# A change to a kernel

A Trainium2 kernel in raw Bass. Each change is traced through the code before it is run; then its result is given, and at the end why.

## The inputs

From the reference program:

~~~python
D_MODEL = 1024
BATCH = 1
SEQ = 256
DEPTH = 1
GRID_W = 64
CTX_LEN = 256
EPS = 1e-6
DN_HEADS = 4
DN_DK = 128
DN_DV = 128
DN_KEY = DN_HEADS * DN_DK
DN_VAL = DN_HEADS * DN_DV
DN_CONV = 3
CHUNK = 64
SC_WIDTH = 512
SC_CONV = 3
FN_GROUPS = 4
FN_GROUP_DIM = 128
FN_WIDTH = FN_GROUPS * FN_GROUP_DIM
N_BRANCH = 3
D_FF = ((8 * D_MODEL // 3 + 255) // 256) * 256
IN_SIZES = (2 * DN_KEY + DN_VAL, DN_VAL, 4 * DN_HEADS, 3 * SC_WIDTH, FN_WIDTH)
N_IN = 2 * DN_KEY + DN_VAL + DN_VAL + 4 * DN_HEADS + 3 * SC_WIDTH + FN_WIDTH
DEPTH_2 = 2
HEAD_DIM = 64
ROPE_BASE = 10000.0
CHUNK_2 = 128
D_RET = D_MODEL // 2
D_MLSTM = D_MODEL // 2
H_RET = D_RET // HEAD_DIM
H_MLSTM = D_MLSTM // HEAD_DIM
CONV_W = 3
AB_IN = 4 * D_RET + 4 * D_MLSTM + 4 * H_MLSTM
AB_SPLITS = tuple(int(s) for s in np.cumsum([D_RET] * 4 + [D_MLSTM] * 4))
H_ATTN = D_MODEL // HEAD_DIM
H_KV = 4
GQA_G = H_ATTN // H_KV
WINDOW = 128
BLK = 128
ATTN_IN = D_MODEL + 2 * H_KV * HEAD_DIM
def setup_inputs(seed=0):
    out = dict(first_inputs(seed))
    for name, value in second_inputs(seed + 1).items():
        if name != "x":
            out[name + "_2"] = value
    return out
def setup_inputs(seed=0):
    import zlib
    import numpy as np
    out = dict(_drawn_inputs(seed))
    spreads = {}
    factors = {'ctx': 12.032,
     'c_ctx': 20.693,
     'norm1_g': 6.198,
     'dn_a_log': 2.978,
     'dn_onorm_g': 35.307,
     'b_gate': 8.0,
     'norm2_g': 8.0,
     'final_g': 2.683,
     'norm_w_2': 5.555,
     'ret_norm_w_2': 8.0,
     'mlstm_conv_b_2': 64.0,
     'mlstm_norm_w_2': 46.26,
     'attn_q_norm_w_2': 21.458,
     'attn_k_norm_w_2': 8.0,
     'attn_sink_2': 8.0}
    for name, (base, spread) in spreads.items():
        noise = np.random.default_rng([zlib.crc32(name.encode()), seed]).standard_normal(out[name].shape)
        drawn = base * np.exp(spread * noise) if base else spread * noise
        out[name] = jnp.asarray(drawn.astype(out[name].dtype))
    for name, factor in factors.items():
        out[name] = (out[name] * factor).astype(out[name].dtype)
    return out
~~~

## The kernel

This version passes the check below. Parts that the changes do not touch are left out, as marked.

~~~python
import numpy as np
import concourse.bass as bass
import concourse.mybir as mybir
F32 = mybir.dt.float32
F32R = mybir.dt.float32r
ALU = mybir.AluOpType
ACT = mybir.ActivationFunctionType
AX = mybir.AxisListType
P = 128
D = 1024
KD = D // P
L = 256
T = 2 * L
# ... lines 14 to 18 left out
BANKS = 8
# ... lines 20 to 24 left out
MODS_FIRST = 9
EPS = 1e-6
# ... lines 27 to 38 left out
    at, n = {}, 0
    for name, w in parts:
        at[name] = (n, n + w)
# ... lines 42 to 51 left out
ALL_POOL = ("z", "scc", "sx", "sb", "fn", "mg", "mv", "mo")
def make_plan():
    tile, chunks, entries, entry_of, fences = {}, [], [], {}, []
    def add(*key):
        tile[key] = len(tile)
# ... lines 57 to 62 left out
    def entry(words, keys):
# ... lines 64 to 68 left out
        by = 1 if keys[0][0] in ALL_POOL else len(entries) % 2
        nth = sum(e["by"] == by for e in entries) + 1
        entries.append({"chunk": len(chunks) - 1, "off": off, "words": words, "by": by, "nth": nth})
    def split(name, i, keys, words=KD * P):
# ... lines 73 to 94 left out
    mods = [0]
    def mod(count=1):
        for _ in range(count):
            n = mods[0]
            if n < MODS:
                chunk("mod", n)
                direct([("modrow", n)])
            if 0 < n <= MODS:
                add("modcol", n - 1)
# ... lines 104 to 109 stand in the diff
                norm(early)
# ... lines 111 to 126 stand in the diff
    split("w_ba", 0, [("ba", 0)])
    for j in range(6, 16):
# ... lines 129 to 150 left out
        two = (2 * s, 2 * s + 1)
# ... lines 152 to 196 left out
        split("w_o", j, [("wo", 2 * j), ("wo", 2 * j + 1)])
    norm("a2")
# ... lines 199 to 205 stand in the diff
        split("w_ab", j, [(what, i), (what, i + 1)])
    for i in range(4):
# ... lines 208 to 266 left out
        split("w_abo", j, [("abo", 2 * j), ("abo", 2 * j + 1)])
    norm("b2")
# ... lines 269 to 275 stand in the diff
        add("akss", i)
    for i in range(2):
# ... lines 278 to 309 left out
def build(nc, dram, out):
# ... lines 311 to 313 left out
    words = [0]
    def sb(name, shape, at=None, dt=F32):
        n = int(np.prod(shape[1:]))
        start = words[0] if at is None else at
        assert start + n <= limit, (name, start + n, limit)
        if at is None:
            words[0] += n
        return nc.alloc_sbuf_tensor_at(name, list(shape), dt, offset=base + 4 * start)
# ... lines 322 to 326 left out
    phase_at = words[0]
    c1 = sb("const_1", [P, NC1])
    words[0] = phase_at + max(NC1, NC2)
    modrow_at = words[0]
    modrow = sb("modrow", [P, 2, 256])
    mods = sb("mods", [P, 3, 48, 2])
    coef = sb("coef", [P, 6, KD, 2])
    tiny_at = words[0]
# ... lines 335 to 341 stand in the diff
    h_hi = sb("h_hi", [P, KD, T], dt=F32R)
    h_lo = sb("h_lo", [P, KD, T], dt=F32R)
    arena = words[0]
# ... lines 345 to 347 left out
    def CA(name):
        a, b = CALL[name]
        return call[:, a:b]
    def K1(name):
        a, b = C1[name]
        return c1[:, a:b]
    ident = CA("ident")
    sqh = sb("sqh", [P, KD, T], h_at)
    sqh2 = sb("sqh2", [P, KD, T], arena)
    hraw = sb("hraw", [P, 4, T], arena + 16384)
# ... lines 358 to 362 left out
    a2 = arena + 12288
# ... lines 364 to 398 left out
    c2 = sb("const_2", [P, NC2], phase_at)
# ... lines 400 to 411 left out
    qd = sb("qd", [P, 2, 4, P], arena + 5120)
# ... lines 413 to 419 stand in the diff
    cb2 = sb("cb2", [P, 3, 520], arena + 18432)
# ... lines 421 to 453 left out
    ps = nc.alloc_psum_tensor("ps", [P, BANKS, 512], F32)
    psum_full = nc.alloc_semaphore("psum_full")
    bank_free = [nc.alloc_semaphore(f"bank_free{i}") for i in range(BANKS)]
# ... lines 457 to 463 left out
    def sem(name):
        if name not in named:
            named[name] = nc.alloc_semaphore(name)
        return named[name]
    def full(eng, *key):
        eng.wait_ge(psum_full, tile[key] + 1)
    def evacuated(eng, *key):
        eng.wait_ge(bank_free[tile[key] % BANKS], tile[key] // BANKS + 1)
    def bank(*key):
        return ps[:, tile[key] % BANKS, :]
    def free(ins, *key):
        ins.then_inc(bank_free[tile[key] % BANKS], 1)
    def chunk_landed(eng, n):
        eng.wait_ge(landed[n % RAW], 16 * (n // RAW + 1))
    def entry_split(eng, e):
        eng.wait_ge(lo_ready[entries[e]["by"]], entries[e]["nth"])
# ... lines 480 to 493 left out
        def link(ins):
            own[who] += 1
            ins.then_inc(s, 1)
            eng.wait_ge(s, own[who])
# ... lines 498 to 502 left out
    def softplus_act(act, link, name, r, midway=None):
        act.wait_ge(sem(name + "_x"), 1)
        link(nc.scalar.activation(r[:, 1, :], r[:, 0, :], ACT.Abs))
        nc.scalar.activation(r[:, 1, :], r[:, 1, :], ACT.Exp, scale=-1.0).then_inc(sem(name + "_e"), 1)
# ... lines 507 to 510 left out
    def softplus_dve(dve, link, name, r, tmp):
        V = nc.vector
# ... lines 513 to 517 left out
        link(V.reciprocal(tmp, tmp))
# ... lines 519 to 522 left out
    def scan_dve(dve, src, dst, op, start, done):
        V = nc.vector
        for d in range(2):
            rr = slice(32 * d, 32 * d + 32)
            turn = 1 if d == 0 else -1
            for c in range(NC):
                tk = slice(CH * c, CH * c + CH)
                ins = V.tensor_tensor_scan(dst[rr, tk][:, ::turn], CA("ones")[rr, :], src[rr, tk][:, ::turn], start,
                                           ALU.mult, op)
# ... lines 532 to 537 stand in the diff
    def _(sp):
        sp.dma_start(small[:, 0:NSMALL], dram["small"]).then_inc(sem("small_in"), 16)
        sp.dma_start(call[:], dram["const_all"]).then_inc(sem("small_in"), 16)
        sp.dma_start(res_c[:], dram["ctx"]).then_inc(sem("x_in"), 16)
        sp.dma_start(res_l[:], dram["x"]).then_inc(sem("x_in"), 16)
        for n, ch in enumerate(chunks):
            if n >= RAW:
                old = chunks[n - RAW]
                if old["last"] is not None:
                    sp.wait_ge(psum_full, old["last"] + 1)
                for e in old["entries"]:
                    entry_split(sp, e)
            src = dram[ch["name"]][ch["i"]]
            sp.dma_start(raw[n % RAW][:, 0:src.shape[1]], src).then_inc(landed[n % RAW], 16)
            if n == MODS_FIRST + 4:
                sp.dma_start(c1[:], dram["const_1"]).then_inc(sem("c1_in"), 16)
            if (ch["name"], ch["i"]) == ("ffn_in0", 0):
                full(sp, "ydn", KD - 1)
                sp.dma_start(res_c[:], dram["ctx_2"]).then_inc(sem("ctx2_in"), 16)
                sp.dma_start(c2[:], dram["const_2"]).then_inc(sem("ctx2_in"), 16)
            if (ch["name"], ch["i"]) == ("w_at", 0):
                full(sp, "fo1", 3 * KD - 1)
                sp.dma_start(window[:], dram["window"]).then_inc(sem("window_in"), 16)
        evacuated(sp, "fo2", 3 * KD - 1)
        sp.dma_start(out, res_l[:]).then_inc(sem("stored"), 16)
        sp.wait_ge(sem("stored"), 16)
    @block.gpsimd
    def _(pool):
        link = linker(pool, "pool", pool_own)
# ... lines 567 to 569 left out
                nc.gpsimd.tensor_tensor(wl[e % SPLIT][:, 0:entries[e]["words"]], part(e),
                                        wh[e % SPLIT][:, 0:entries[e]["words"]].bitcast(F32),
                                        ALU.subtract).then_inc(lo_ready[1], 1)
# ... lines 573 to 608 left out
    def _(pe):
# ... lines 610 to 612 left out
        def begin(*key):
            t = tile[key]
            assert t == nexts[0], (key, t, nexts[0])
            nexts[0] += 1
            if t >= BANKS:
                pe.wait_ge(bank_free[t % BANKS], t // BANKS)
            return ps[:, t % BANKS, :]
        def close(ins):
            ins.then_inc(psum_full, 1)
# ... lines 622 to 629 left out
        def dense(key, xh, xl, nk, cols, before=None):
# ... lines 631 to 663 left out
        def hdense(key, cols, first=None):
# ... lines 665 to 667 left out
        modn = [0]
        def mod_one():
# ... lines 670 to 673 left out
            if n < MODS:
                w = slot("mod", n)
                b = begin("modrow", n)
                for k in range(KD):
                    j = k % 4
                    o = SMALL["cvec"][0] + 16 * min(n // 24, 1) + 2 * k
                    ins = nc.tensor.matmul(b[32 * j:32 * j + 32, 0:256], small[:, o:o + 32],
                                           w[:, 256 * k:256 * k + 256], start=(k < 4), stop=(k >= 4),
                                           skip_group_check=True)
# ... lines 683 to 688 left out
                                           start=True, stop=True)
                close(ins)
# ... lines 691 to 715 stand in the diff
                entry_split(pe, e)
            bs = [begin(*key) for key in keys]
# ... lines 718 to 729 left out
        def ffn(nm, norm_name, halves, early=None, after=None):
            cols = slice(T - L * halves, T)
# ... lines 732 to 755 stand in the diff
            hdense(("qkv", m), ALL)
            if m % 2:
# ... lines 758 to 760 left out
        for what in ("z", "scc", "sx", "sb", "fn"):
            for i in range(4):
                hdense((what, i), LAT)
                if i % 2:
                    if what != "z":
                        pe.wait_ge(sem("l2_sq"), m + 1)
                        close(nc.tensor.matmul(begin("l2", m), CA("ones"), sqr[:, m % 2, :], start=True, stop=True))
# ... lines 768 to 800 left out
        for br, (gate, y, src) in enumerate((("g1", "ysc", scy), ("g2", "yfn", fy))):
# ... lines 802 to 885 left out
                    ins = nc.tensor.matmul(b[near, 64 * i:64 * i + 64], B["A"][far, d, i, near],
                                           B["TT"][far, d, i, far], start=True, stop=True)
# ... lines 888 to 942 left out
        for i in range(2):
            pe.wait_ge(sem("o_sq"), i + 1)
            b = begin("oss", i)
            close(nc.tensor.matmul(b, CA("mean_128"), vbf(i), start=True, stop=True))
# ... lines 947 to 955 left out
        mod(2)
# ... lines 957 to 965 stand in the diff
        for what, src, x in (("rswq", "rq", lq), ("rswk", "rk", lk)):
            for i in range(4):
                evacuated(pe, src, i)
                b = begin(what, i)
                close(nc.tensor.matmul(b[:, 0:L], K2("swap"), x[:, i, L:T], start=True, stop=True))
        def turn(what, src):
            for c in range(NC):
                b = begin(what, c)
                for i in range(4):
                    ins = nc.tensor.transpose(b[:, P * i:P * i + P], src[:, i, CH * c:CH * c + CH], ident)
# ... lines 976 to 1048 left out
        for s in range(NC):
            cc = chunk_of(s)
# ... lines 1051 to 1087 left out
            if s < 3:
                for d, c in enumerate(cc):
# ... lines 1090 to 1096 left out
        for i in range(4):
            mod((2, 0, 1, 0)[i])
            pe.wait_ge(sem("msq"), i + 1)
            close(nc.tensor.matmul(begin("mss", i), CA("mean_64"), msq[:, i % 2, :], start=True, stop=True))
        mod()
# ... lines 1102 to 1110 stand in the diff
            pe.wait_ge(sem("k_sq"), i + 1)
            close(nc.tensor.matmul(begin("akss", i), CA("mean_64"), asq[:, i, :], start=True, stop=True))
# ... lines 1113 to 1115 left out
        def query_sums(i):
            pe.wait_ge(sem("q_sq"), i + 1)
            b = begin("aqss", i)
            for qt in range(2):
                ins = nc.tensor.matmul(b[:, 2 * qt:2 * qt + 2], asq[:, i % 2, P * qt:P * qt + P],
                                       CA("mean_64")[:, 0:P:64], start=True, stop=True)
# ... lines 1122 to 1131 left out
        for u in range(-1, 16 + 2):
# ... lines 1133 to 1143 left out
            if 1 <= u <= 16:
                pe.wait_ge(sem("p_ready"), u)
                for hf in range(2):
                    b = begin("pt", u - 1, hf)
                    for c in range(NC):
                        ins = nc.tensor.transpose(b[:, P * c:P * c + P], sc3[:, (u - 1) % 3, hf, P * c:P * c + P],
                                                  ident)
# ... lines 1151 to 1161 left out
                close(ins)
        for m in range(KD):
# ... lines 1164 to 1170 stand in the diff
        link = linker(act, "act", act_own)
        A = nc.scalar.activation
        eps = S("eps")
        modn = [0]
        def hi(e):
# ... lines 1176 to 1180 left out
            A(wh[e % SPLIT][:, 0:x["words"]], part(e), ACT.Copy).then_inc(hi_ready, 1)
        ahead = splitter(hi)
        def mod(count=1):
            for _ in range(count):
                n = modn[0]
                modn[0] += 1
                if n < MODS:
                    full(act, "modrow", n)
                    free(A(modrow[:, n % 2, :], bank("modrow", n)[:, 0:256], ACT.Copy), "modrow", n)
        def square(name, k, nm_res, dst=sqh):
# ... lines 1191 to 1203 stand in the diff
                    evacuated(act, *of(k))
                    square(name, k, nm_res, dst)
        def shift(name, nidx, nm_res):
            lay, sec = nidx // 2, 3 * (nidx % 2)
            for k in range(KD):
                act.wait_ge(sem(name + "_mul"), k + 1)
                for r, cc in nm_res:
                    v = 0 if r is res_l else 1
                    ins = A(h_hi[:, k, cc], hraw[:, k % 4, cc], ACT.Identity,
                            bias=mods[:, lay, 8 * sec + k, v:v + 1])
                ins.then_inc(sem(name + "_hi"), 1)
        def decay(d, n):
            if d + n == 0:
                act.wait_ge(sem("ctx2_in"), 32)
            if n < 8:
                A((Wd if d == 0 else Wb)[:, 4 * (n % 2) + n // 2, :], K2("dist_f" if d == 0 else "dist_b"), ACT.Exp,
                  scale=S("lgb")[:, 8 * d + n:8 * d + n + 1])
            else:
                A(QD[:, d, n - 8, :], K2("pos_f" if d == 0 else "pos_b"), ACT.Exp,
                  scale=S("lgp")[:, 2 * (n - 8) + d:2 * (n - 8) + d + 1])
        CT, LT = (res_c, slice(0, L)), (res_l, slice(L, T))
        def final_squares(k):
            A(sqh[:, k, L:T], res_l[:, k, :], ACT.Square)
            A(sqh[:, k, 0:L], res_l[:, k, :], ACT.Square, scale=S("fing")[:, k:k + 1]).then_inc(sem("b1_sq"), 1)
        def ffn(nm, halves, early=None, after=None):
            c0 = T - L * halves
            for g, (k0, nk) in enumerate(GROUPS):
# ... lines 1231 to 1238 stand in the diff
                        if j >= 4:
                            act.wait_ge(sem("g_split" + nm), j - 3)
                        free(A(sil[:, j % 4, c0:T], bank("fa" + nm, j)[:, c0:T], ACT.Silu), "fa" + nm, j)
                        ahead("fb" + nm, j)
                        mod(sprinkled(nm, j))
                    if j > k0:
                        i = j - 1
                        evacuated(act, "fb" + nm, i)
                        A(gh[:, i - k0, c0:T], sil[:, i % 4, c0:T], ACT.Copy).then_inc(sem("g_hi" + nm), 1)
                for m in range(KD):
                    ahead("fo" + nm, KD * g + m, depth=min(SPLIT, KD * (3 - g) + 2 - m))
                    if nm == "0" and g < 2 and m < 6:
                        decay(g, 2 * m)
                        decay(g, 2 * m + 1)
                    if g == 2 and after == "c1":
                        behind(after, m, lambda k: ("fo" + nm, 2 * KD + k), (CT, LT))
                    if g == 2 and after == "b1":
                        for k in ((m - 2,) if m < KD - 1 else (m - 2, m - 1, m)):
                            if k >= 0:
                                evacuated(act, "fo0", 2 * KD + k)
                                final_squares(k)
# ... lines 1260 to 1266 stand in the diff
        shift("a1", 0, (CT, LT))
        act.wait_ge(sem("cb_zero"), 1)
        for m in range(13):
            if m < 12:
# ... lines 1271 to 1274 left out
                A(cb[:, m % 3, 1:1 + L], bank("qkv", m)[:, 0:L], ACT.Copy)
                free(A(cb[:, m % 3, L + 2:L + 2 + 4 * (GRID + 1)].rearrange("p (r w) -> p r w", r=4)[:, :, 0:GRID],
                       bank("qkv", m)[:, L:T].rearrange("p (r w) -> p r w", r=4), ACT.Copy), "qkv", m)
# ... lines 1278 to 1289 left out
        A(rows[0:64, 0, :], bank("ba", 0)[0:64, :], ACT.Identity, bias=S("dtb")[0:64, :]).then_inc(sem("dsp_x"), 1)
# ... lines 1291 to 1354 left out
        for s in range(NC):
            cs = chunk_of(s)
            lat = s >= 2
            for d in range(2):
# ... lines 1359 to 1370 left out
                A(B["E"][:, d], B["E"][:, d], ACT.Exp, scale=-1.0).then_inc(sem("D"), 1)
            mod(2)
            if lat:
                for d in range(2):
                    n = 2 * s + d
                    act.wait_ge(sem("E2"), n - 3)
                    A(B["E"][:, d], B["E"][:, d], ACT.Exp, scale=-1.0).then_inc(sem("DT"), 1)
# ... lines 1378 to 1408 left out
        for i in range(2):
            full(act, "oss", i)
            free(A(B["kd"][:, i].rearrange("p a b -> p (a b)"), bank("oss", i), ACT.Sqrt, bias=eps), "oss", i)
# ... lines 1412 to 1416 left out
        for k in range(KD):
            evacuated(act, "ydn", k)
            A(mgh[:, k, :], merged[:, k, :], ACT.Copy).then_inc(sem("mg_hi"), 1)
        mod(2)
# ... lines 1421 to 1436 stand in the diff
                ahead(what, i)
                full(act, what, i)
                free(A(dst[:, i, :], bank(what, i), ACT.Copy, scale=sc), what, i)
        A(tin2[:, 32:40], S("lgp"), ACT.Exp, scale=float(CH))
        act.wait_ge(sem("kdec_log"), 1)
        A(tin2[:, 0:16], tin2[:, 16:32], ACT.Exp).then_inc(sem("decays"), 1)
        def values(what):
            for half in range(2):
                for c in range(NC):
                    ahead(what, half, c)
                    full(act, what, half, c)
                    free(A(vext[:, c, 2 * half:2 * half + 2, :, 0:64],
                           bank(what, half, c)[:, 0:256].rearrange("p (t i e) -> p t i e", i=2, e=64), ACT.Copy),
# ... lines 1450 to 1478 left out
        def conv_silu(m):
            dst = lq[:, m, :] if m < 4 else lk[:, m - 4, :]
            act.wait_ge(sem("mconv_sum"), m + 1)
            A(dst.rearrange("p (r w) -> p r w", r=2),
              cy2[:, m % 2, 0:2 * (L + 1)].rearrange("p (r w) -> p r w", r=2)[:, :, 0:L], ACT.Silu,
              bias=S("mcb")[:, m:m + 1]).then_inc(sem("mconv_done"), 1)
# ... lines 1485 to 1504 left out
        A(scr[0:64, 0, :], scr[0:64, 1, :], ACT.Identity, bias=S("gatef")[0:64, :]).then_inc(sem("mlf_x"), 1)
# ... lines 1506 to 1517 left out
        for s in range(NC):
            cc = chunk_of(s)
# ... lines 1520 to 1542 left out
        for k in range(KD):
            if k >= 4:
                act.wait_ge(sem("mout_ready"), k - 3)
            A(rmh[:, k, :], (rout if k < 4 else mout)[:, k % 4, :], ACT.Copy).then_inc(sem("rm_hi"), 1)
# ... lines 1547 to 1557 stand in the diff
            ahead("ak", i)
            full(act, "ak", i)
            A(asq[:, i, :], bank("ak", i), ACT.Square).then_inc(sem("k_sq"), 1)
            free(A(ak[:, i, :], bank("ak", i), ACT.Copy, scale=S("knw")), "ak", i)
        for c in range(NC):
            ahead("av", 0, c)
            full(act, "av", 0, c)
            free(A(va[:, c], bank("av", 0, c)[:, 0:256].rearrange("p (t e) -> p t e", t=2), ACT.Copy), "av", 0, c)
        ahead("aq", 0)
        for i in range(2):
            full(act, "akss", i)
            free(A(ars[:, i, :], bank("akss", i), ACT.Sqrt, bias=eps), "akss", i)
        def query_root(i):
            full(act, "aqss", i)
            free(A(rq[:, i, :], bank("aqss", i)[:, 0:4], ACT.Sqrt, bias=S("eps64"), scale=64.0), "aqss", i)
# ... lines 1573 to 1583 left out
        for u in range(16 + 2):
            if u == 1:
                mod(3)
            if u < 16:
                act.wait_ge(sem("s_ready"), u + 1)
                t4 = tin4[:, u % 3, :]
                for hf in range(2):
                    A(sc3[:, u % 3, hf, :], sc3[:, u % 3, hf, :], ACT.Exp, bias=t4[:, 2 + hf:3 + hf],
                      accum_out=t4[:, 4 + hf:5 + hf])
                    ins = A(t4[:, 6 + hf:7 + hf], S("sink")[:, 2 * (u // 2) + hf:2 * (u // 2) + hf + 1], ACT.Exp,
                            bias=t4[:, 2 + hf:3 + hf])
                ins.then_inc(sem("e_ready"), 1)
            if 1 <= u <= 16:
                w_ = u - 1
                for hf in range(2):
                    full(act, "pt", w_, hf)
                    free(A(PTa[:, w_ % 2, hf], bank("pt", w_, hf).rearrange("p (c q) -> p c q", c=NC), ACT.Copy),
                         "pt", w_, hf)
            if u >= 2:
                full(act, "ao", u - 2)
                A(aoh[:, (u - 2) // 2, P * (u % 2):P * (u % 2) + P], bank("ao", u - 2)[:, 0:P],
                  ACT.Copy).then_inc(sem("ao_hi"), 1)
# ... lines 1606 to 1612 stand in the diff
    @block.vector
    def _(dve):
        link = linker(dve, "dve", dve_own)
        V = nc.vector
        modn = [0]
        def lo(e):
            if entries[e]["by"] == 0:
                dve.wait_ge(hi_ready, e + 1)
                V.tensor_tensor(wl[e % SPLIT][:, 0:entries[e]["words"]], part(e),
                                wh[e % SPLIT][:, 0:entries[e]["words"]].bitcast(F32),
                                ALU.subtract).then_inc(lo_ready[0], 1)
        ahead = splitter(lo)
        def mod(count=1):
            for _ in range(count):
                n = modn[0]
                modn[0] += 1
                if 0 < n <= MODS:
                    n -= 1
                    full(dve, "modcol", n)
                    lay, c = n // 24, n % 24
                    o = 48 * lay + 2 * c
                    bias = S("bmod")[:, o:o + 2].unsqueeze(2).to_broadcast([P, 2, 2])
                    free(V.tensor_tensor(mods[:, lay, 2 * c:2 * c + 2, :],
                                         bank("modcol", n)[:, 0:4].rearrange("p (m v) -> p m v", m=2), bias,
                                         ALU.add), "modcol", n)
                    if c in (7, 19):
                        evacuated(dve, "modcol", n)
                        i = 2 * lay + (c == 19)
                        sec = 1 if c == 7 else 4
# ... lines 1642 to 1652 stand in the diff
                        dve.wait_ge(sem(name + "_h"), k - 3)
# ... lines 1654 to 1662 stand in the diff
                    for r, cc in halves:
                        v = 0 if r is res_l else 1
                        ins = V.scalar_tensor_tensor(h_lo[:, i, cc], hraw[:, i % 4, cc],
                                                     mods[:, lay, 8 * sec + i, v:v + 1],
                                                     h_hi[:, i, cc].bitcast(F32), ALU.add, ALU.subtract)
                    ins.then_inc(sem(name + "_h"), 1)
        CT, LT = (res_c, slice(0, L)), (res_l, slice(L, T))
        def ffn(nm, lay, halves, early=None):
            c0 = T - L * len(halves)
# ... lines 1672 to 1678 stand in the diff
                    if j < k0 + nk:
                        ahead("fa" + nm, j)
                        ahead("fb" + nm, j)
                        evacuated(dve, "fa" + nm, j)
                        full(dve, "fb" + nm, j)
                        free(V.tensor_tensor(sil[:, j % 4, c0:T], bank("fb" + nm, j)[:, c0:T], sil[:, j % 4, c0:T],
                                             ALU.mult), "fb" + nm, j)
                        mod(sprinkled(nm, j))
                    if j > k0:
                        i = j - 1
                        dve.wait_ge(sem("g_hi" + nm), i + 1)
                        V.tensor_tensor(gl[:, i - k0, c0:T], sil[:, i % 4, c0:T],
                                        gh[:, i - k0, c0:T].bitcast(F32), ALU.subtract).then_inc(sem("g_split" + nm), 1)
                for m in range(KD):
                    ahead("fo" + nm, KD * g + m, depth=min(SPLIT, KD * (3 - g) + 2 - m))
                    full(dve, "fo" + nm, KD * g + m)
                    if g:
                        evacuated(dve, "fo" + nm, KD * (g - 1) + m)
                    for i, (r, cc) in enumerate(halves):
                        v = 0 if r is res_l else 1
                        ins = V.scalar_tensor_tensor(r[:, m, :], bank("fo" + nm, KD * g + m)[:, cc],
                                                     mods[:, lay, 40 + m, v:v + 1], r[:, m, :], ALU.mult, ALU.add)
# ... lines 1701 to 1707 stand in the diff
        norm("a1", 0, (CT, LT))
        def conv(dst, src, w, n):
            link(V.tensor_scalar(dst[:, 0:n], src[:, 0:n], w[:, 0:1], None, ALU.mult))
            link(V.scalar_tensor_tensor(dst[:, 0:n], src[:, 1:n + 1], w[:, 1:2], dst[:, 0:n], ALU.mult, ALU.add))
            return V.scalar_tensor_tensor(dst[:, 0:n], src[:, 2:n + 2], w[:, 2:3], dst[:, 0:n], ALU.mult, ALU.add)
# ... lines 1713 to 1762 left out
            free(V.tensor_tensor(scy[:, i, :], bank("sb", i)[:, 0:L], scy[:, i, :], ALU.mult), "sb", i)
# ... lines 1764 to 1792 left out
        for s in range(NC):
# ... lines 1794 to 1814 left out
                    ins = V.scalar_tensor_tensor(B["A"][:, d, i], bank("KK", n)[:, P * i:P * i + P], be,
                                                 B["E"][:, d, i], ALU.mult, ALU.mult)
# ... lines 1817 to 1820 left out
                    ins = V.tensor_tensor(Xc[h, d, 0], B["A"][h, d, :, h], mask, ALU.mult)
                ins.then_inc(sem("x0_ready"), 1)
                for h in HALF:
                    ins = V.tensor_copy(Ac[h, d], B["A"][h, d, :, h])
# ... lines 1825 to 1889 left out
            if lat:
                for d in range(2):
# ... lines 1892 to 1894 left out
                    src = bank("O", n).rearrange("p (h e) -> p h e", h=4)
# ... lines 1896 to 1930 left out
        for m in range(KD):
            ahead("wo", m, depth=min(SPLIT, KD + 2 - m))
# ... lines 1933 to 1939 stand in the diff
                                  S("poscol")[:, d:d + 1], None, ALU.mult)
        ins.then_inc(sem("kdec_log"), 1)
# ... lines 1942 to 1954 stand in the diff
            return V.tensor_tensor(x, x, tmp, ALU.add)
        mod(3)
        for k in range(KD):
            ahead(("rq", "rk")[k // 4], k % 4)
            V.scalar_tensor_tensor(res_l[:, k, :], res_l[:, k, :], S("fing")[:, k:k + 1], rfin[:],
# ... lines 1960 to 1982 left out
        for s in range(NC):
            cc = chunk_of(s)
# ... lines 1985 to 2005 left out
            for what, d in jobs:
# ... lines 2007 to 2009 left out
                src = bank(what, s).rearrange("p (t e) -> p t e", t=4)
# ... lines 2011 to 2026 left out
        def head_gain(x, ssname, gain, rdy, tiles=range(4)):
# ... lines 2028 to 2078 left out
        for s in range(NC):
            cc = chunk_of(s)
# ... lines 2081 to 2110 left out
            for d, c in enumerate(cc):
# ... lines 2112 to 2117 left out
                src = bank("MN", n).rearrange("p (t e) -> p t e", t=4)
# ... lines 2119 to 2144 left out
        def project(what, lay, halves):
            for m in range(KD):
                ahead(what, m, depth=min(SPLIT, KD + 2 - m))
                full(dve, what, m)
                for r, cc in halves:
                    v = 0 if r is res_l else 1
                    src = bank(what, m)[:, cc] if len(halves) == 2 else bank(what, m)[:, 0:L]
                    ins = V.scalar_tensor_tensor(r[:, m, :], src, mods[:, lay, 16 + m, v:v + 1], r[:, m, :],
                                                 ALU.mult, ALU.add)
# ... lines 2154 to 2163 stand in the diff
            t = artmp[:, z % 2, :]
            full(dve, *sw)
# ... lines 2166 to 2171 left out
        for z in range(2):
            link(rotate(ak[:, z, L:T], ("aksw", z), z))
            evacuated(dve, "akss", z)
            link(V.reciprocal(ars[:, z, :], ars[:, z, :]))
# ... lines 2176 to 2186 left out
        for u in range(16 + 3):
            if u < 16:
# ... lines 2189 to 2191 left out
                for hf in range(2):
                    full(dve, "as", u, hf)
                    by = rq[:, u // 2, 2 * (u % 2) + hf:2 * (u % 2) + hf + 1]
# ... lines 2195 to 2204 left out
            if 1 <= u <= 16:
# ... lines 2206 to 2209 left out
                link(V.reciprocal(t4[:, 4:6], t4[:, 4:6]))
                V.tensor_tensor(sc3[:, w_ % 3], sc3[:, w_ % 3], t4[:, 4:6].unsqueeze(2).to_broadcast([P, 2, T]),
                                ALU.mult).then_inc(sem("p_ready"), 1)
            if u >= 3:
                w_ = u - 3
                dve.wait_ge(sem("ao_hi"), w_ + 1)
                o = slice(P * (w_ % 2), P * (w_ % 2) + P)
# ... lines 2217 to 2223 stand in the diff
def _feat(a):
    return a.reshape(-1, P).T
def _chunks(w, cols=512):
    k, n = w.shape
    return np.ascontiguousarray(w.reshape(k // P, P, n // cols, cols).transpose(2, 1, 0, 3)).reshape(
        n // cols, P, k // P * cols)
# ... lines 2230 to 2235 left out
def _constants():
# ... lines 2237 to 2251 left out
    c1 = np.zeros((P, NC1))
# ... lines 2253 to 2267 left out
    c2 = np.zeros((P, NC2))
# ... lines 2269 to 2299 left out
def layout(a):
# ... lines 2301 to 2344 left out
    ca, c1, c2, window = _constants()
    ab = a["ab_w_in_2"][0]
    mg = np.zeros((D, P), f)
    for z, at in enumerate((0, 64, 32, 96)):
        mg[:, at:at + 8] = ab[:, 4096 + 8 * z:4104 + 8 * z]
    at = a["attn_w_in_2"][0]
# ... lines 2351 to 2379 left out
    for nm, w1, w2 in (("0", a["w_ffn_in"][0], a["w_ffn_out"][0]), ("1", a["ffn_w_in_2"][0], a["ffn_w_out_2"][0]),
                       ("2", a["ffn_w_in_2"][1], a["ffn_w_out_2"][1])):
        arrays["ffn_in" + nm] = ffn_in(w1)
        for g, (k0, nk) in enumerate(GROUPS):
            arrays["ffn_out%s_%d" % (nm, g)] = _tiles(w2[P * k0:P * (k0 + nk)])
    return arrays
def kernel(**inputs):
# ... lines 2387 to 2390 left out
    for name, a in layout({k: np.asarray(v) for k, v in inputs.items()}).items():
        a = np.ascontiguousarray(a)
        arrays["in_" + name] = a
        dram[name] = nc.dram_tensor("in_" + name, a.shape, mybir.dt.from_np(a.dtype), kind="ExternalInput").ap()
# ... lines 2395 to 2399 left out
~~~

## The check

Each version is built for the chip and then run in the instruction-level simulator with its race detector on. The run must end, and the outputs must be finite and agree with the reference within bounds. A version can fail by a data race, a semaphore race, a deadlock, NaN or inf, wrong values, a read of memory that it has not written, or a refusal by the build. The simulator fills memory that was never written with NaN and refuses most reads of bytes that still belong to an earlier tile.

## Change 1, to the kernel above

~~~diff
--- before.py
+++ after.py
@@ -104,6 +104,8 @@
             mods[0] += 1
     def norm(name):
         add("ss", name)
+    def spread(name):
+        add("sp", name)
     def ffn(name, early=None):
         for g, (k0, nk) in enumerate(GROUPS):
             if g == 2 and early:
@@ -111,16 +113,22 @@
             for j in range(k0, k0 + nk):
                 if j == 0:
                     load("ffn_in" + name, 0, [("fa" + name, 0), ("fb" + name, 0)])
-                    mod(2 if name == "0" else 3)
+                    mod()
+                    spread({"0": "a2", "1": "b2", "2": "c2"}[name])
+                    mod(1 if name == "0" else 2)
                     use([("fa" + name, 0), ("fb" + name, 0)])
                 else:
                     split("ffn_in" + name, j, [("fa" + name, j), ("fb" + name, j)])
+                if g == 2 and early and j == k0:
+                    spread(early)
                 mod(sprinkled(name, j))
             for mp in range(KD // 2):
                 split("ffn_out%s_%d" % (name, g), mp, [("fo" + name, KD * g + 2 * mp + i) for i in range(2)], nk * P)
     norm("a1")
     for _ in range(MODS_FIRST):
         mod()
+        if mods[0] == 2:
+            spread("a1")
     for j in range(6):
         split("w_in", j, [("qkv", 2 * j), ("qkv", 2 * j + 1)])
         mod()
@@ -199,7 +207,9 @@
     ffn("0", "b1c")
     norm("b1")
     load("w_ab", 0, [("rq", 0), ("rq", 1)])
-    mod(3)
+    mod()
+    spread("b1")
+    mod(2)
     use([("rq", 0), ("rq", 1)])
     for j in range(1, 4):
         what, i = ("rq", "rk")[j // 2], 2 * (j % 2)
@@ -269,7 +279,9 @@
     ffn("1")
     norm("c1")
     load("w_at", 4, [("ak", 0), ("ak", 1)])
-    mod(3)
+    mod()
+    spread("c1")
+    mod(2)
     use([("ak", 0), ("ak", 1)])
     by_token("w_atv", 0, [("av", 0, c) for c in range(NC)])
     for i in range(2):
@@ -335,7 +347,10 @@
     tiny = sb("tiny", [P, 320])
     spare = words[0]
     words[0] += 512
-    rstd = sb("rstd", [P, T])
+    rstdc = sb("rstdc", [P, L])
+    rc = sb("rc", [P, P])
+    rdone = sb("rdone", [P, 8])
+    words[0] += T - L - P - 8
     res_c = sb("res_c", [P, KD, L])
     res_l = sb("res_l", [P, KD, L])
     h_at = words[0]
@@ -413,7 +428,7 @@
     kd2 = sb("kd2", [P, 2, 4, P], work)
     tin2 = tiny
     rfin = sb("rfin", [P, L], arena + 21504)
-    tfin = sb("tfin", [P, L], arena + 21760)
+    tfin = sb("tfin", [P, 64], arena + 21760)
     cfin = tiny[:, 48:56]
     Sr = sb("Sr", [P, 2, 4, 64], spare)
     rtmp = sb("rtmp", [P, 4, L], arena + 16384)
@@ -532,6 +547,17 @@
         ins.then_inc(sem(done), 1)
         dve.wait_ge(sem(done), 1)
     HALF = (slice(0, 64), slice(64, P))
+    def groups_of(name):
+        return {"a2": (2, 3), "b1c": (0, 1), "c2": (2, 3)}.get(name, (0, 1, 2, 3))
+    def group_rows(name):
+        gs = groups_of(name)
+        return slice(32 * gs[0], 32 * gs[-1] + 32)
+    def group_tokens(name, x, g):
+        if name == "b1":
+            return x.rearrange("p (h t) -> p h t", h=2)[:, :, 64 * g:64 * g + 64]
+        return x[:, P * g:P * g + P]
+    def group_cols(name, x):
+        return x.rearrange("p (h t) -> p h t", h=2) if name == "b1" else x
     block_cm = nc.Block()
     block = block_cm.__enter__()
     @block.sync
@@ -691,25 +717,38 @@
         def mod(count=1):
             for _ in range(count):
                 mod_one()
-        def square_sum(name, k, cols, src=sqh):
+        def square_sum(name, k, src=sqh):
             t = tile["ss", name]
             if k == 0:
                 pe.wait_ge(bank_free[t % BANKS], t // BANKS)
             pe.wait_ge(sem(name + "_sq"), k + 1)
-            ins = nc.tensor.matmul(ps[:, t % BANKS, cols], CA("mean_d"), src[:, k, cols], start=(k == 0),
-                                   stop=(k == KD - 1))
+            for g in groups_of(name):
+                ins = nc.tensor.matmul(group_cols(name, ps[32 * g:32 * g + 32, t % BANKS, 0:P]),
+                                       CA("mean_d")[:, 0:32], group_tokens(name, src[:, k, :], g), start=(k == 0),
+                                       stop=(k == KD - 1), skip_group_check=True)
             if k == KD - 1:
                 begin("ss", name)
                 close(ins)
-        def norm(name, cols):
+        def norm(name):
             for k in range(KD):
-                square_sum(name, k, cols)
-        def behind(name, m, cols, src=sqh):
+                square_sum(name, k)
+        def spread(name):
+            pe.wait_ge(sem(name + "_rc"), 1)
+            b = begin("sp", name)
+            gs = groups_of(name)
+            for g in gs:
+                rows_g = slice(32 * g, 32 * g + 32)
+                ins = nc.tensor.matmul(group_tokens(name, b, g),
+                                       ident[rows_g, 32 * g:32 * g + 1].to_broadcast([32, P]),
+                                       group_cols(name, rc[rows_g, :]), start=(g == gs[0]), stop=True,
+                                       skip_group_check=True)
+            close(ins)
+        def behind(name, m, src=sqh):
             if m >= 2:
-                square_sum(name, m - 2, cols, src)
+                square_sum(name, m - 2, src)
             if m == KD - 1:
-                square_sum(name, m - 1, cols, src)
-                square_sum(name, m, cols, src)
+                square_sum(name, m - 1, src)
+                square_sum(name, m, src)
         def dense_pair(keys, xh, xl, out_cols, name):
             es = [entry_of[key] for key in keys]
             for e in es:
@@ -732,24 +771,30 @@
             xh, xl = lambda k: h_hi[:, k, cols], lambda k: h_lo[:, k, cols]
             for g, (k0, nk) in enumerate(GROUPS):
                 if g == 2 and early:
-                    norm(early, slice(0, L))
+                    norm(early)
                 for j in range(k0, k0 + nk):
                     if j == 0:
-                        mod(2 if nm == "0" else 3)
+                        mod()
+                        spread(norm_name)
+                        mod(1 if nm == "0" else 2)
                         dense_pair([("fa" + nm, 0), ("fb" + nm, 0)], xh, xl, cols, norm_name)
                     else:
                         for what in ("fa", "fb"):
                             dense((what + nm, j), xh, xl, KD, cols)
+                    if g == 2 and early and j == k0:
+                        spread(early)
                     mod(sprinkled(nm, j))
                 for m in range(KD):
                     dense(("fo" + nm, KD * g + m), lambda k: gh[:, k, cols], lambda k: gl[:, k, cols], nk, cols,
                           (lambda k: pe.wait_ge(sem("g_split" + nm), k0 + k + 1)) if m == 0 else None)
                     if g == 2 and after:
-                        behind(after, m, slice(0, T))
+                        behind(after, m)
         pe.wait_ge(sem("small_in"), 32)
-        norm("a1", slice(0, T))
+        norm("a1")
         for _ in range(MODS_FIRST):
             mod()
+            if modn[0] == 2:
+                spread("a1")
         hdense_pair([("qkv", 0), ("qkv", 1)], "a1")
         mod()
         for m in range(2, 12):
@@ -957,9 +1002,11 @@
         for m in range(KD):
             dense(("wo", m), lambda k: mgh[:, k, :], lambda k: mgl[:, k, :], KD, slice(0, L),
                   (lambda k: pe.wait_ge(sem("mg_split"), k + 1)) if m == 0 else None)
-            behind("a2", m, slice(L, T))
+            behind("a2", m)
         ffn("0", "a2", 1, "b1c", "b1")
-        mod(3)
+        mod()
+        spread("b1")
+        mod(2)
         hdense_pair([("rq", 0), ("rq", 1)], "b1")
         for what, i in (("rq", 2), ("rq", 3), ("rk", 0), ("rk", 1), ("rk", 2), ("rk", 3)):
             hdense((what, i), ALL)
@@ -1102,9 +1149,11 @@
         for m in range(KD):
             dense(("abo", m), lambda k: rmh[:, k, :], lambda k: rml[:, k, :], KD, ALL,
                   (lambda k: pe.wait_ge(sem("rm_split"), k + 1)) if m == 0 else None)
-            behind("b2", m, slice(0, T))
+            behind("b2", m)
         ffn("1", "b2", 2, None, "c1")
-        mod(3)
+        mod()
+        spread("c1")
+        mod(2)
         hdense_pair([("ak", 0), ("ak", 1)], "c1")
         by_token("av", 0)
         for i in range(2):
@@ -1164,7 +1213,7 @@
             if m == 0:
                 evacuated(pe, "ao", 15)
             dense(("ato", m), lambda k: aoh[:, k, :], lambda k: aol[:, k, :], KD, slice(0, L))
-            behind("c2", m, slice(L, T), sqh2)
+            behind("c2", m, sqh2)
         ffn("2", "c2", 1)
     @block.scalar
     def _(act):
@@ -1191,13 +1240,14 @@
             for r, cc in nm_res:
                 ins = A(dst[:, k, cc], r[:, k, :], ACT.Square)
             ins.then_inc(sem(name + "_sq"), 1)
-        def root(name, cols):
+        def root(name):
+            rows_n = group_rows(name)
             full(act, "ss", name)
-            free(A(rstd[:, cols], bank("ss", name)[:, cols], ACT.Sqrt, bias=eps), "ss", name)
-        def norm(name, cols, nm_res):
+            free(A(rc[rows_n, :], bank("ss", name)[rows_n, 0:P], ACT.Sqrt, bias=eps[rows_n, :]), "ss", name)
+        def norm(name, nm_res):
             for k in range(KD):
                 square(name, k, nm_res)
-            root(name, cols)
+            root(name)
         def behind(name, m, of, nm_res, dst=sqh):
             for k in ((m - 2,) if m < KD - 1 else (m - 2, m - 1, m)):
                 if k >= 0:
@@ -1231,8 +1281,11 @@
                 if g == 2:
                     if early:
                         act.wait_ge(sem("ctx2_in"), 32)
-                        norm(early, CT[1], (CT,))
+                        norm(early, (CT,))
                 for j in range(k0, k0 + nk + 1):
+                    if g == 2 and early and j == k0 + 1:
+                        full(act, "sp", early)
+                        free(A(rstdc[:], bank("sp", early)[:, 0:L], ACT.Copy), "sp", early)
                     if j < k0 + nk:
                         ahead("fa" + nm, j)
                         full(act, "fa" + nm, j)
@@ -1260,7 +1313,7 @@
         act.wait_ge(sem("small_in"), 32)
         A(S("cvec"), S("cvec"), ACT.Silu).then_inc(sem("cst_ready"), 1)
         act.wait_ge(sem("x_in"), 32)
-        norm("a1", slice(0, T), (CT, LT))
+        norm("a1", (CT, LT))
         for _ in range(MODS_FIRST):
             mod()
         ahead("qkv", 0, depth=2)
@@ -1421,16 +1474,19 @@
         for m in range(KD):
             ahead("wo", m, depth=min(SPLIT, KD + 2 - m))
             behind("a2", m, lambda k: ("wo", k), (LT,))
-        root("a2", slice(L, T))
+        root("a2")
         mod(2)
         shift("a2", 1, (LT,))
         ffn("0", 1, "b1c", "b1")
         full(act, "ss", "b1")
-        A(tfin[:], bank("ss", "b1")[:, L:T], ACT.Identity, scale=EPS).then_inc(sem("fin_eps"), 1)
+        A(tfin[:], bank("ss", "b1")[:, 64:P], ACT.Identity, scale=EPS).then_inc(sem("fin_eps"), 1)
+        A(rc[:, 64:P], bank("ss", "b1")[:, 64:P], ACT.Sqrt, bias=eps)
         act.wait_ge(sem("fin_both"), 1)
-        A(rstd[:, L:T], tfin[:], ACT.Sqrt).then_inc(sem("fin_root"), 1)
-        free(A(rfin[:], bank("ss", "b1")[:, L:T], ACT.Sqrt, bias=eps), "ss", "b1")
-        mod(3)
+        free(A(rc[:, 0:64], tfin[:], ACT.Sqrt), "ss", "b1")
+        mod()
+        full(act, "sp", "b1")
+        A(rfin[:], bank("sp", "b1")[:, L:T], ACT.Copy).then_inc(sem("fin_copied"), 1)
+        mod(2)
         shift("b1", 2, (CT, LT))
         for what, dst, sc in (("rq", lq, 1.0), ("rk", lk, 0.125)):
             for i in range(4):
@@ -1547,11 +1603,11 @@
         for m in range(KD):
             ahead("abo", m, depth=min(SPLIT, KD + 2 - m))
             behind("b2", m, lambda k: ("abo", k), (CT, LT))
-        root("b2", slice(0, T))
+        root("b2")
         mod(3)
         shift("b2", 3, (CT, LT))
         ffn("1", 2, None, "c1")
-        root("c1", slice(0, T))
+        root("c1")
         mod(3)
         shift("c1", 4, (CT, LT))
         for i in range(2):
@@ -1606,7 +1662,7 @@
         for m in range(KD):
             ahead("ato", m, depth=min(SPLIT, KD + 2 - m))
             behind("c2", m, lambda k: ("ato", k), (LT,), sqh2)
-        root("c2", slice(L, T))
+        root("c2")
         mod(3)
         shift("c2", 5, (LT,))
         ffn("2", 1)
@@ -1642,11 +1698,13 @@
                         g = S("gain")[:, 8 * i:8 * i + 8].unsqueeze(2).to_broadcast([P, KD, 2])
                         link(V.scalar_tensor_tensor(coef[:, i], mods[:, lay, 8 * sec:8 * sec + 8, :], 1.0, g,
                                                     ALU.add, ALU.mult))
-        def inverse(name, cols):
+        def inverse(name):
+            rows_n = group_rows(name)
             evacuated(dve, "ss", name)
-            link(V.reciprocal(rstd[:, cols], rstd[:, cols]))
+            V.reciprocal(rc[rows_n, :], rc[rows_n, :]).then_inc(sem(name + "_rc"), 1)
         def norm(name, idx, halves):
             lay, sec = idx // 2, 3 * (idx % 2)
+            full(dve, "sp", name)
             for k in range(KD + 1):
                 if k < KD:
                     if k >= 4:
@@ -1654,9 +1712,16 @@
                     for r, cc in halves:
                         v = 0 if r is res_l else 1
                         by = cfin[:, k:k + 1] if (name, v) == ("b1", 0) else coef[:, idx, k, v:v + 1]
-                        ins = V.scalar_tensor_tensor(hraw[:, k % 4, cc], r[:, k, :], by, rstd[:, cc],
+                        root_inv = bank("sp", name)[:, cc]
+                        if name == "b1":
+                            root_inv = bank("sp", name)[:, 0:L] if v == 0 else rstdc[:]
+                        ins = V.scalar_tensor_tensor(hraw[:, k % 4, cc], r[:, k, :], by, root_inv,
                                                      ALU.mult, ALU.mult)
                     ins.then_inc(sem(name + "_mul"), 1)
+                    if k == KD - 1:
+                        if name == "b1":
+                            dve.wait_ge(sem("fin_copied"), 1)
+                        free(V.memset(rdone[:], 0.0), "sp", name)
                 if k > 0:
                     i = k - 1
                     dve.wait_ge(sem(name + "_hi"), i + 1)
@@ -1672,7 +1737,7 @@
             for g, (k0, nk) in enumerate(GROUPS):
                 if g == 2:
                     if early:
-                        inverse(early, slice(0, L))
+                        inverse(early)
                 for j in range(k0, k0 + nk + 1):
                     if j == 0:
                         mod(2 if nm == "0" else 3)
@@ -1701,7 +1766,7 @@
                     free(ins, "fo" + nm, KD * g + m)
         dve.wait_ge(sem("small_in"), 32)
         dve.wait_ge(sem("x_in"), 32)
-        inverse("a1", slice(0, T))
+        inverse("a1")
         for _ in range(MODS_FIRST):
             mod()
         ahead("qkv", 0, depth=2)
@@ -1933,7 +1998,7 @@
             full(dve, "wo", m)
             free(V.scalar_tensor_tensor(res_l[:, m, :], bank("wo", m)[:, 0:L], mods[:, 0, 16 + m, 0:1],
                                         res_l[:, m, :], ALU.mult, ALU.add), "wo", m)
-        inverse("a2", slice(L, T))
+        inverse("a2")
         norm("a2", 1, (LT,))
         for d in range(2):
             ins = V.tensor_scalar(tin2[:, 16 + 8 * d:24 + 8 * d], S("lgb")[:, 8 * d:8 * d + 8],
@@ -1942,13 +2007,11 @@
         ffn("0", 0, (LT,), "b1c")
         link(V.tensor_tensor(cfin, coef[:, 2, :, 0], S("fing"), ALU.mult))
         dve.wait_ge(sem("fin_eps"), 1)
-        V.scalar_tensor_tensor(tfin[:], tfin[:], EPS * EPS, bank("ss", "b1")[:, 0:L],
+        V.scalar_tensor_tensor(tfin[:], tfin[:], EPS * EPS, bank("ss", "b1")[:, 0:64],
                                ALU.add, ALU.add).then_inc(sem("fin_both"), 1)
-        dve.wait_ge(sem("fin_root"), 1)
-        link(V.reciprocal(rstd[:, L:T], rstd[:, L:T]))
+        inverse("b1")
+        evacuated(dve, "sp", "b1c")
         norm("b1", 2, (CT, LT))
-        evacuated(dve, "ss", "b1")
-        link(V.reciprocal(rfin[:], rfin[:]))
         def rope(x, swapped, tmp):
             V.tensor_tensor(tmp, swapped, K2("rope_s"), ALU.mult)
             link(V.tensor_tensor(x, x, K2("rope_c"), ALU.mult))
@@ -2154,10 +2217,10 @@
                 free(ins, what, m)
         dve.wait_ge(sem("x2_ready"), 8)
         project("abo", 1, (CT, LT))
-        inverse("b2", slice(0, T))
+        inverse("b2")
         norm("b2", 3, (CT, LT))
         ffn("1", 1, (CT, LT))
-        inverse("c1", slice(0, T))
+        inverse("c1")
         norm("c1", 4, (CT, LT))
         mod(3)
         def rotate(x, sw, z):
@@ -2217,7 +2280,7 @@
                 free(V.tensor_tensor(aol[:, w_ // 2, o], bank("ao", w_)[:, 0:P], aoh[:, w_ // 2, o].bitcast(F32),
                                      ALU.subtract), "ao", w_)
         project("ato", 2, (LT,))
-        inverse("c2", slice(L, T))
+        inverse("c2")
         norm("c2", 5, (LT,))
         ffn("2", 2, (LT,))
     block_cm.__exit__(None, None, None)
~~~

### Trace

1. The hunks, in the diff's order.
   - Plan: `spread(name)` adds a PSUM tile `("sp", name)` for a1, a2, b1c, b1, b2, c1 and c2. For a1 it comes when `mods[0] == 2`.
   - SBUF: `rstd` becomes `rstdc`, `rc`, `rdone` and padding. `tfin` shrinks to 64 words.
   - Helpers `groups_of`, `group_rows`, `group_tokens`, `group_cols`.
   - PE: `square_sum` writes 32-partition groups in columns 0:128. The new `spread` waits for `name + "_rc"` and fills an sp bank. Its calls are placed in the a1 prologue, `ffn`, b1 and c1.
   - ACT: `root` writes `rc`. The b1c bank is copied to `rstdc`. The b1 block is rewritten, with `fin_copied` replacing `fin_root`.
   - DVE: `inverse` works on `rc` and increments `_rc`. `norm` reads the sp bank and frees it at `k == KD - 1` through a memset of `rdone`. The b1 block drops two reciprocals.

2. Space. The old `rstd` took T = 512 words. The new total is 256 + 128 + 8 + (512 - 256 - 128 - 8 = 120) = 512. Later addresses are unchanged, so this closes.

3. Do the grouped sums give the right values? For a1, group g writes partitions 32g to 32g+31 and columns 0:128 from tokens 128g to 128g+127, with `CA("mean_d")[:, 0:32]` as stationary operand (M = 32). `start=(k == 0)` is issued once per group. The Trainium skill's PSUM page says such a clear covers the bank times the quadrants written, so the four groups do not clear each other. For a2 and c2 the groups are 2 and 3, tokens 256 to 511, rows 64:128. This agrees with `group_rows`. For b1c the rows are 0:64 and the tokens 0 to 255.

4. Does `spread` give the right values? The stationary operand is `ident[rows_g, 32g:32g+1]` broadcast to [32, 128], which has a one only on row 32g. The output on all 128 partitions is therefore `rc[32g, :]`, placed in columns 128g to 128g+127. Only the first group starts; the others write disjoint columns whose bits are clear and overwrite. For b1 the output shape is [128, 2, 64] and the moving operand is [32, 2, 64]. Half 0 receives `rc[:, 0:64]`, the combined root, and half 1 receives `rc[:, 64:128]`, the plain root. `norm` uses `bank[:, 0:L]` for `res_l` and `rstdc` for `res_c`, and `rfin` takes L:T. The values agree.

5. The spread matmuls have K = 32 at partitions 0, 32, 64 and 96, so they are four row tiles writing one bank and the same quadrants. The PSUM page of the Trainium skill warns that different row tiles may not do this at the same time, and nothing waits between them. It is a hazard on silicon. Whether the race detector models it cannot be read from the code, so it stays a possible B.

6. Is `rc` ordered? `root` reads an ss bank after `full` and writes `rc`. `inverse` waits for `evacuated(dve, "ss", name)`, and PE waits for `_rc`. The next write of `rc` follows a `full` on a later ss tile, which PE closes after the earlier spread. For b1, ACT's free comes with the second `rc` write, after `fin_both`. This closes.

7. Who frees each sp bank, and when? For all but b1c it is `free(V.memset(rdone[:], 0.0), "sp", name)` inside DVE's `norm`, after the eight multiplies. PE's `begin` waits with `pe.wait_ge(bank_free[t % BANKS], t // BANKS)`, BANKS = 8. So sp must be freed before the eighth tile after it can begin.

8. The a1 prologue by hand. The tile numbers are: ss a1 = 0. First mod: modrow 0 = 1. Second mod: modrow 1 = 2, modcol 0 = 3. Then `mods[0] == 2`, so sp a1 = 4. Then modrow 2 = 5, modcol 1 = 6, modrow 3 = 7, modcol 2 = 8, modrow 4 = 9, modcol 3 = 10, modrow 5 = 11, modcol 4 = 12. The body of `direct` is left out. That modrow is a tile is shown by `begin("modrow", n)`, and that modcol is one by `add("modcol", n - 1)`.

9. Which of these can start? Tile 8 needs bank 0, ss a1, freed by ACT's `root`. Tiles 9 and 10 need banks 1 and 2, freed by ACT's modrow copies. Tile 11 needs bank 3, freed by DVE on modcol 0. Tile 12 uses 12 % 8 = 4 and needs `bank_free[4]` at 1. Its only earlier user is sp a1, so it needs the free inside `norm("a1", ...)`.

10. Can DVE reach that free? DVE's printed order is `inverse("a1")`, then `for _ in range(MODS_FIRST): mod()`, then `ahead("qkv", 0, depth=2)`, then `norm("a1", 0, (CT, LT))`. With MODS_FIRST = 9 the mods run n = 0 to 8 and DVE does `full(dve, "modcol", n)` for columns 0 to 7. At the sixth mod it waits for `psum_full` at 13, which is the close of tile 12. PE cannot begin tile 12 until DVE's `norm` frees bank 4. DVE cannot enter `norm` until tile 12 closes. This is a cycle.

11. Could another increment of `bank_free[4]` open it? `free` maps a tile to its own bank. The next free of bank 4 belongs to tile 12 itself. The ACT engine frees only ss and modrow tiles here, and its b1c copy is much later. Could a different order inside one mod avoid it? After sp come modrow 2 to 8 and modcol 1 to 7, which is 14 tiles, and all must close before DVE's `norm`. Any order puts an eighth one among them, and PE begins tiles strictly in order because of `assert t == nexts[0]`. The cycle remains.

12. Did the earlier code avoid this? It had no sp tile. ss a1 was freed by ACT's `root` before the mods, and its result sat in SBUF `rstd` until `norm`. The new tile holds a bank across the whole prologue.

13. The other sp tiles. For a2, b1, b2, c1 and c2, PE issues one mod, sp, then one or two more mods before a dense pair. At most sp, two modrows, two modcols and the two pair tiles are open, and DVE's `norm` is reached without waiting for those mods: it precedes `mod(2)` or `mod(3)` on DVE. Those fit within eight. For b1c, ACT copies and frees one trip later, which fits.

14. The b1 block. After `fin_eps`, ACT issues `A(rc[:, 64:P], bank("ss", "b1")[:, 64:P], ...)` with no wait, while DVE reads `bank("ss", "b1")[:, 0:64]`. ACT's `rfin` copy and DVE's `bank("sp", "b1")[:, 0:L]` reads are unordered too. The same PSUM page counts read against read on one bank and quadrant as a collision. This would be a B candidate, but it is far later than the prologue.

15. Weighing. The bank 4 cycle between PE and DVE in the a1 prologue holds on every schedule and is met before any qkv matmul. The row-tile writes of step 5 run just before it but are only a possible report, and the reads of step 14 are never reached. The forecast is that the kernel stops with PE waiting for `bank_free[4]` and DVE waiting for `psum_full`.

Verdict before the run: it deadlocks (chance of passing: 3 in 100).

### Result

The version failed with a data race.

~~~text
PsumBankConflict: PSUM bank conflict (core 0): PE WRITE(ps) and the earlier PE WRITE(ps) both use PSUM bank 4, partitions 0-31, and nothing orders them: the earlier instruction is PE instruction #51 and engine PE is only synchronized with PE instructions through #40. PSUM collision: two Tensor Engine matmuls from different row tiles (stationary operands at SBUF partitions 0 and 32, tiling mode 32x128) write the same PSUM bank quadrant (partitions 0-127 and 0-127) without ordering. The PE array runs different row tiles of one tiling mode concurrently; on trn2 this is NRT error 1004 (PSUM_COLLISION) at 4 or more fp32 columns per matmul and silently wrong sums at 1-2 columns.
Prior Instruction I-1349 :  PE Matmult wait:S[a1_rc]>=1 out=[dt.float32@ps_set+2048:[[4096, 128], [1, 128]]] in=[dt.float32@rc_66_set:[[128, 32], [1, 128]], dt.float32@const_all_59_set:[[896, 32], [0, 128]]] start_tensor_calc=True stop_tensor_calc=True tile_size=(32, 128) tile_position=(0, 0) 
Current Instruction I-1350 :  PE Matmult out=[dt.float32@ps_set+2176:[[4096, 128], [1, 128]]] in=[dt.float32@rc_66_set+4096:[[128, 32], [1, 128]], dt.float32@const_all_59_set+28704:[[896, 32], [0, 128]]] start_tensor_calc=False stop_tensor_calc=True tile_size=(32, 128) tile_position=(32, 0) 
~~~

## Trying a fix

Step 5 names it: I-1349 and I-1350, K = 32 at partitions 0 and 32, both write bank 4 unordered. Contracting over all 128 rows of `rc` leaves one row tile. Step 10's a1 cycle and step 14's two unordered PSUM reads are hidden behind it and are mended too.

~~~diff
--- before.py
+++ after.py
@@ -128,6 +128,5 @@
     for _ in range(MODS_FIRST):
         mod()
-        if mods[0] == 2:
-            spread("a1")
+    spread("a1")
     for j in range(6):
         split("w_in", j, [("qkv", 2 * j), ("qkv", 2 * j + 1)])
@@ -738,8 +737,7 @@
             gs = groups_of(name)
             for g in gs:
-                rows_g = slice(32 * g, 32 * g + 32)
                 ins = nc.tensor.matmul(group_tokens(name, b, g),
-                                       ident[rows_g, 32 * g:32 * g + 1].to_broadcast([32, P]),
-                                       group_cols(name, rc[rows_g, :]), start=(g == gs[0]), stop=True,
+                                       ident[:, 32 * g:32 * g + 1].to_broadcast([P, P]),
+                                       group_cols(name, rc[:, :]), start=(g == gs[0]), stop=True,
                                        skip_group_check=True)
             close(ins)
@@ -794,6 +792,5 @@
         for _ in range(MODS_FIRST):
             mod()
-            if modn[0] == 2:
-                spread("a1")
+        spread("a1")
         hdense_pair([("qkv", 0), ("qkv", 1)], "a1")
         mod()
@@ -1480,6 +1477,6 @@
         ffn("0", 1, "b1c", "b1")
         full(act, "ss", "b1")
+        A(rc[:, 64:P], bank("ss", "b1")[:, 64:P], ACT.Sqrt, bias=eps)
         A(tfin[:], bank("ss", "b1")[:, 64:P], ACT.Identity, scale=EPS).then_inc(sem("fin_eps"), 1)
-        A(rc[:, 64:P], bank("ss", "b1")[:, 64:P], ACT.Sqrt, bias=eps)
         act.wait_ge(sem("fin_both"), 1)
         free(A(rc[:, 0:64], tfin[:], ACT.Sqrt), "ss", "b1")
@@ -1706,4 +1703,6 @@
             lay, sec = idx // 2, 3 * (idx % 2)
             full(dve, "sp", name)
+            if name == "b1":
+                dve.wait_ge(sem("fin_copied"), 1)
             for k in range(KD + 1):
                 if k < KD:
@@ -1720,6 +1719,4 @@
                     ins.then_inc(sem(name + "_mul"), 1)
                     if k == KD - 1:
-                        if name == "b1":
-                            dve.wait_ge(sem("fin_copied"), 1)
                         free(V.memset(rdone[:], 0.0), "sp", name)
                 if k > 0:
~~~

Every spread matmul now spans partitions 0 to 127, so queue order suffices. a1 fills all of `rc` first, so rows outside a group are finite and meet zeros. sp a1 becomes tile 18, after modcol 7 as tile 17, so DVE reaches `norm` without needing its bank. The `fin_eps` and `fin_copied` waits separate the b1 reads. The risk is a left-out line that relies on the old order; that seems small. Chance of passing: 82 in 100.

The patched version read memory that it had not written, or went out of bounds.

~~~text
RuntimeError: Attempt to read data for sbuf tensor rc_66 (id: 23) accessed memory that's potentially conflicting with
  - d_aT_100 (line 332, 
~~~

### A second try, on top of the first

The first fault is gone, but the first patch fell short: it contracted over bytes of `rc` that were no longer its own. The message, cut after "(line 332,", names a read of `rc_66` in conflict with `d_aT_100`. That tensor's placement is left out; likely it lies over the space of the old `rstd`. For a2, `root` and `inverse` write only `group_rows`, partitions 64 to 127, while the patched matmul reads `rc[:, :]`; rows 0 to 63, last written for a1, were likely taken over since. b1c and c2 are partial in the same way. The repair tried here keeps one row tile per bank in a spread and reads only rows written for that name. `group_rows(name)` supplies both: 64 rows for a2, b1c and c2, and 128 for the others.

~~~diff
--- before.py
+++ after.py
@@ -737,7 +737,8 @@
             gs = groups_of(name)
             for g in gs:
+                rows_n = group_rows(name)
                 ins = nc.tensor.matmul(group_tokens(name, b, g),
-                                       ident[:, 32 * g:32 * g + 1].to_broadcast([P, P]),
-                                       group_cols(name, rc[:, :]), start=(g == gs[0]), stop=True,
+                                       ident[rows_n, 32 * g:32 * g + 1].to_broadcast([32 * len(gs), P]),
+                                       group_cols(name, rc[rows_n, :]), start=(g == gs[0]), stop=True,
                                        skip_group_check=True)
             close(ins)
~~~

For each name, the rows read are now exactly those that `root` and `inverse` have just written. Both matmuls of a partial spread start at the same partition, 64 for a2 and c2 or 0 for b1c, with K = 64, so no two row tiles meet in a bank. The selected row is still 32g. What remains is an overlay in left-out lines that conflicts with `rdone` or with b1c's wider use of `rc`; both seem unlikely. Chance of passing: 83 in 100.

The patched version passed the check.

The run confirms K = 64 for a2, c2 and b1c: neither the collision nor the `rc_66` refusal returns. It was not run on a chip. The patches cure the row-tile fault; the moved a1 spread and the two b1 edits were never run alone. The patched version gives up concurrent row tiles and the overlap of the b1 multiplies with the `rfin` copy. The overlay of `d_aT_100` on the old `rstd` space was a guess at left-out lines. For b1 the rows of `rc` are written by two ACT lines of its own block and by `inverse`, not by `root` as the second try says of every name; they are still all 128.

## Why change 1 failed

The deciding rule, in the message and on the Trainium skill's PSUM page, is that different row tiles may not write one bank and quadrant at the same time. Issue order on PE does not prevent it, and disjoint columns do not help. Before the change the norms had no such piece: the printed sums contracted over all 128 partitions in one row tile, and their root went to `rstd` (for b1 to `rfin` too) with no second matmul.

A chip would be harmed: that page measured error 1004 from 4 fp32 columns per matmul upward, and each of these writes 128.

The first try met a second rule. A zero in the stationary operand does not excuse the rows it multiplies: all of them are read, so each must still belong to the tensor and hold what was written for it. For a2, `root` and `inverse` refresh only partitions 64 to 127. That a1 once filled the other rows is no protection after another tensor has taken their bytes.

The trace in hindsight. Step 5 found the fault but left it "a possible B" because the detector's model "cannot be read from the code". The result counts this conflict as a data race, so the detector does model it. Step 15 then ranked the deadlock first while saying that the row-tile writes "run just before it". Tile 4 is written before PE reaches tile 12, so the conflict is met first.

The cycle of steps 8 to 11 recounts correctly, but no run showed it. The patched version lacks it: sp a1 is tile 18, behind every tile that DVE's prologue mods need, and bank 2's next user is tile 26.

Step 14's two unordered pairs were not reported by a run either. They are ordered now: `fin_eps` follows both ACT reads, and `fin_copied` is awaited before the b1 multiplies.

Step 13 counts one tile too few for b1, b2, c1 and c2 where the mods still run. The modcol tile of the mod before the spread is open too, since DVE frees it only after `norm`. That makes eight tiles, which still fit in eight banks.

Of the steps that decide, 3 and 4 hold: the group rows and the values of the spread are as traced.

To carry over. When a matmul is cut into pieces of K = 32 or K = 64 at different start partitions, check that pieces from different row tiles do not write one PSUM bank and quadrant without ordering, even in disjoint columns. When the contraction is widened to cure that, check that every added row is still owned and written. Rank such a fault against a later deadlock by which instruction runs first.
